# A change to a kernel

A Trainium2 kernel in raw Bass. Each change is traced through the code before it is run; then its result is given, and at the end why.

## The inputs

From the reference program:

~~~python
D_MODEL = 1024
BATCH = 1
SEQ = 256
DEPTH = 2
GRID_W = 64
Q_BLOCK = 128
EPS = 1e-6
A_HEADS = 8
A_KV_HEADS = 2
A_GROUP = A_HEADS // A_KV_HEADS
A_HEAD_DIM = 64
AXIAL_THETA = 10000.0
B_HEADS = 8
B_QK_DIM = 32
B_V_DIM = 2 * B_QK_DIM
B_ROT_DIM = B_QK_DIM // 4
ROPE_THETA = 500000.0
C_HEADS = 8
C_Q_RANK = 384
C_KV_RANK = 256
C_NOPE_DIM = 64
C_ROPE_DIM = 32
C_V_DIM = 64
MLA_THETA = 10000.0
N_BRANCH = 3
BRANCH_W = 512
D_FF = 4 * D_MODEL
A_Q_W = A_HEADS * A_HEAD_DIM
A_KV_W = A_KV_HEADS * A_HEAD_DIM
B_QK_W = B_HEADS * 2 * B_QK_DIM
B_V_W = B_HEADS * B_V_DIM
GATE_W = N_BRANCH * D_MODEL
IN_SIZES = (A_Q_W, A_KV_W, A_KV_W, B_QK_W, B_QK_W, B_V_W, C_Q_RANK, C_KV_RANK, C_ROPE_DIM, GATE_W)
IN_COLS = A_Q_W + 2 * A_KV_W + 2 * B_QK_W + B_V_W + C_Q_RANK + C_KV_RANK + C_ROPE_DIM + GATE_W
D_POOL = D_MODEL // 2
POOL_WINDOWS = (2, 4, 8, 16)
N_POOL_GROUPS = len(POOL_WINDOWS)
POOL_GROUP = D_POOL // N_POOL_GROUPS
D_ATTN = D_MODEL // 2
HEAD_DIM = 64
TOP_K = 2
def setup_inputs(seed=0):
    out = dict(first_inputs(seed))
    for name, value in second_inputs(seed + 1).items():
        if name != "x":
            out[name + "_2"] = value
    return out
def setup_inputs(seed=0):
    import zlib
    import numpy as np
    out = dict(_drawn_inputs(seed))
    spreads = {}
    factors = {'a_q_norm': 8.0, 'a_k_norm': 8.0, 'b_subln': 3.457, 'c_q_norm': 8.0, 'c_kv_norm': 8.0}
    for name, (base, spread) in spreads.items():
        noise = np.random.default_rng([zlib.crc32(name.encode()), seed]).standard_normal(out[name].shape)
        drawn = base * np.exp(spread * noise) if base else spread * noise
        out[name] = __import__('jax').numpy.asarray(drawn.astype(out[name].dtype))
    for name, factor in factors.items():
        out[name] = (out[name] * factor).astype(out[name].dtype)
    return out
~~~

## The kernel

This version passes the check below. Parts that the changes do not touch are left out, as marked.

~~~python
import math
from contextlib import ExitStack
import concourse.bass as bass
import numpy as np
from concourse import mybir
F32 = mybir.dt.float32
F32R = mybir.dt.float32r
U32 = mybir.dt.uint32
ALU = mybir.AluOpType
ACT = mybir.ActivationFunctionType
AX = mybir.AxisListType
D, S, DEPTH, GRID_W, EPS = 1024, 256, 2, 64, 1e-6
P = 128
NTOK = S // P
KD = D // P
A_HEADS, A_KV, A_DIM = 8, 2, 64
B_HEADS, B_QK, B_ROT = 8, 32, 8
C_HEADS, C_QRANK, C_KVRANK, C_NOPE, C_ROPE, C_V = 8, 384, 256, 64, 32, 64
C_DIM = C_NOPE + C_ROPE
HV = 64
HEADS = 8
YW = HEADS * HV
NBR = 3
D_FF, D_FF2, D_FFE, NEXP = 4096, 2816, 3584, 8
POOL_WINDOWS = (2, 4, 8, 16)
PATTERNS = ((128, 1), (512, 4), (2048, 16))
W = 512
OA_Q, OA_K, OA_V = 0, 512, 640
OB_Q, OB_K, OB_V = 768, 1280, 1792
OC_Q, OC_KV, OC_KR = 2304, 2688, 2944
MIX_W = 2976
GATE_W = NBR * D
# ... lines 33 to 41 left out
ROPE_W = 2 * (64 + B_ROT + C_ROPE)
TAB_W = P + NTOK * ROPE_W + P
BIG_W = 2 * NTOK * S + NTOK * len(POOL_WINDOWS) * S + 2 * P
def rope_rows(pos, dim, theta):
    inv = np.float32(theta) ** (-np.arange(0, dim, 2, dtype=np.float32) / np.float32(dim))
    ang = pos.astype(np.float32)[:, None] * inv[None, :].astype(np.float32)
    c, s = np.cos(ang), np.sin(ang)
    return np.concatenate([c, c], 1), np.concatenate([-s, s], 1)
def make_tables():
# ... lines 51 to 55 left out
    iota = np.tile(np.arange(P), (P, 1))
    small = np.concatenate([np.eye(P), rope, iota], 1).astype(np.float32)
    d = t[:, None] - t[None, :]
    count = sum(((d >= 0) & (d % dil == 0) & (d <= win)).astype(np.float32) for win, dil in PATTERNS)
# ... lines 60 to 68 left out
    return small, big
def columns(w, rows, c0, width, k0=0, per=4):
    for k in range(0, rows, per * P):
        n = min(per * P, rows - k) // P
        yield (lambda r, k=k, n=n: w(r, k0 + k, n * P, c0, width).rearrange("(c p) n -> p c n", p=P), n, width)
def at_layer(w, rows):
    flat = w.rearrange("l r n -> (l r) n")
    def get(layer, k, n, c0, width):
        if isinstance(layer, int):
            return flat[layer * rows + k:layer * rows + k + n, c0:c0 + width]
        return flat[bass.ds(layer * rows + k, n), c0:c0 + width]
    return get
def ffn_steps(groups, gated):
    up = ("gate", "up") if gated else ("up",)
    for g in range(groups + 1):
        for n, kind in enumerate(up):
            if g < groups:
                yield kind, g, 0
                if n == 0 and g:
                    yield "turn", g - 1, 0
                yield kind, g, 1
# ... lines 90 to 92 left out
            if g:
                if gated:
                    yield "down", g - 1, n
                else:
                    yield "down", g - 1, 0
                    yield "down", g - 1, 1
FF1_STEPS = list(ffn_steps(D_FF // W, False))
FF2_STEPS = list(ffn_steps(-(-D_FF2 // W), True))
FFE_STEPS = list(ffn_steps(D_FFE // W, True))
TILE_STEPS = ("gate", "up", "down")
def ffn_tiles(steps, gate, up, down, hidden):
    for kind, g, k in steps:
        w = min(W, hidden - g * W)
        if kind in ("gate", "up"):
            yield from columns(gate if kind == "gate" else up, D // 2, g * W, w, k0=k * D // 2)
        elif kind == "down":
            yield from columns(down, w, k * W, W, k0=g * W)
RAW, RAW_E, SPLIT = 3, 6, 2
CREDIT = {"lo": RAW, "used": SPLIT, "fA": NTOK, "fB": NTOK, "fC": NTOK, "xn": 1, "fG": 1}
TURNS1 = [("ln1", 4), ("cc", 4), ("qa", 2), ("ka", 2), ("qb", 2), ("kb", 2), ("pa", 8), ("pb", 8),
          ("qc", 4), ("kc", 4), ("pc", 8), ("y", 6), ("mrg", 4), ("ln2", 4), ("ff", 16)]
TURNS2 = [("mix", 4), ("dt", 2), ("q2", 2), ("k2", 2), ("p2", 8), ("y2", 4), ("ffn", 4), ("ff", 12)]
TURNS3 = TURNS2[:-1] + [("rt", 1), ("place", 1)]
TURNSE = [("take", 2), ("give", 1), ("ff", 7)]
def starts(turns):
    out, at = {}, 0
    for name, n in turns:
        out[name] = at
        at += n
    return out, at
STEP_LAYER1 = 68
STEP_EXPERT = 3
PLAIN = ("qa", "ka", "qb", "kb", "pa", "pb", "qc", "kc", "pc", "q2", "k2", "p2", "rt", "place",
         "give")
def rises(tiles, turns, a, b, c, norms, powers, banks, branches, preps=0, relu=0):
    return dict(fG=0, lo=tiles, used=tiles, hi=tiles, tp=starts(turns)[1],
                th=sum(n for name, n in turns if name not in PLAIN), fA=NTOK * a, fB=NTOK * b, fC=NTOK * c, xn=NTOK * norms, pw=powers, sb=banks, br=branches, prep=preps, relu=relu)
R1 = rises(72, TURNS1, 20, 13, 1, 2, 10, 32, 3, 4, 16)
RF = rises(0, [], 0, 0, 0, 1, 2, 0, 0)
R2 = rises(49, TURNS2, 16, 4, 1, 2, 8, 8, 1)
R3 = rises(13, TURNS3, 4, 3, 0, 2, 8, 8, 1)
RE = rises(42, TURNSE, 0, 0, 1, 0, 0, 0, 0)
RE.update(fA=7, fB=7, fG=4)
class Span:
    def __init__(self, turns, rise, base, turn=0, tiles=(), ring=RAW, first=0):
        self.start, self.turn, self.rise, self.base = starts(turns)[0], turn, rise, base
        self.tiles, self.ring, self.first = tiles, ring, first
    def value(self, fixed, rise):
        return self.turn * rise + fixed if rise else fixed
    def at(self, name, k):
        return self.value(self.base[name] + CREDIT.get(name, 0) + k, self.rise[name])
    def bank(self, k):
        return (self.base["tp"] + k) % 2
    def empty(self, k):
        return self.value((self.base["tp"] + k) // 2 + 1, self.rise["tp"] // 2)
    def turned(self, k):
        return self.value((self.base["tp"] + k) // 2 + 2, self.rise["tp"] // 2)
    def landed(self, j):
        return self.value(16 * ((self.tile(j) - self.first) // self.ring + 1), 16 * (self.rise["lo"] // self.ring))
    def buffer(self, j):
        return (self.tile(j) - self.first) % self.ring
    def tile(self, j):
        return self.base["lo"] + j
def after(base, rise, rounds=1):
    return {k: base[k] + rise[k] * rounds for k in rise}
BASE1 = {k: 0 for k in R1}
BASEF = after(BASE1, R1, DEPTH)
BASE2 = after(BASEF, RF)
BASE3 = after(BASE2, R2)
BASEE = after(BASE3, R3)
def build(nc, a, out):
    ctx = ExitStack()
    with ctx:
        def sb(name, shape, dt=F32):
            return ctx.enter_context(nc.sbuf_tensor(name, shape, dt))
        def sem(name):
            return ctx.enter_context(nc.semaphore(name))
        x_sb = sb("x_res", [P, NTOK, D])
        hT = sb("hT", [P, 2, 16, S], F32R)
        work = sb("work", [P, 20288])
        raw = sb("raw", [P, RAW, 4 * W])
        whi = sb("w_high", [P, SPLIT, 4 * W], F32R)
        wlo = sb("w_low", [P, SPLIT, 4 * W], F32R)
        gains = sb("gains", [P, G2_W])
        tab = sb("tables", [P, TAB_W])
        probs = sb("probs", [P, 4, NTOK, S])
        probsT = sb("probsT", [P, 2, NTOK, S])
        scr = sb("scratch", [P, W])
        negmax = sb("negmax", [P, 32, NTOK])
        rowsum = sb("rowsum", [P, 32, NTOK])
        rinv = sb("rinv", [P, 32, NTOK])
        meansq = sb("meansq", [P, 2, 16])
        rstd = sb("rstd", [P, 2, 16])
        neghalf = sb("neghalf", [P, 16])
        lam = sb("lam", [P, 8])
# ... lines 188 to 196 left out
        psum = ctx.enter_context(nc.psum_tensor("acc", [P, 8, W], F32))
        SETS = {"A": (0, 1), "B": (2, 3), "C": (4, 5)}
        TB = (6, 7)
        def region(at, *shape):
            n = int(np.prod(shape))
            v = work[:, at:at + n]
            return v if len(shape) == 1 else v.rearrange("p (a b) -> p a b", a=shape[0])
# ... lines 204 to 218 left out
        count = big[:, 0:NTOK * S].rearrange("p (a b) -> p a b", a=NTOK)
# ... lines 220 to 234 left out
        s_hi, s_lo, s_used = sem("w_high_ready"), sem("w_low_ready"), sem("w_tile_used")
# ... lines 236 to 257 left out
        WIN_W = [W] * 5 + [MIX_W - 5 * W] + [W] * 6
# ... lines 259 to 262 left out
        T_UQ = len(tiles1)
        UQ_W = (W, 256)
        for g in range(2):
            tiles1 += columns(uq, C_QRANK, g * W, UQ_W[g])
        T_UKV = len(tiles1)
        for g in range(2):
            tiles1 += columns(ukv, C_KVRANK, g * W, W, per=1)
        T_BR = len(tiles1)
# ... lines 271 to 273 left out
        T_OUT = len(tiles1)
        for h in range(2):
            tiles1 += columns(w_o, D, h * W, W)
        T_FF = len(tiles1)
        tiles1 += ffn_tiles(FF1_STEPS, None, ff1, ff2, D_FF)
        assert len(tiles1) == R1["lo"]
# ... lines 280 to 285 left out
        T_POOL = len(mixer2)
# ... lines 287 to 293 left out
        tiles3 = fix(mixer2, 1)
        assert len(tiles2) == R2["lo"] and len(tiles3) == R3["lo"], (len(tiles2), len(tiles3))
        wge, wue, wde = (at_layer(a[n].rearrange("m e r c -> (m e) r c"), r) for n, r in (
            ("moe_wg_2", D), ("moe_wu_2", D), ("moe_wd_2", D_FFE)))
        tilese = list(ffn_tiles(FFE_STEPS, wge, wue, wde, D_FFE))
        assert len(tilese) == RE["lo"]
        span1 = lambda r: Span(TURNS1, R1, BASE1, r, tiles1)
        spanf = Span([], RF, BASEF)
        span2 = Span(TURNS2, R2, BASE2, 0, tiles2)
        span3 = Span(TURNS3, R3, BASE3, 0, tiles3)
        spane = lambda r: Span(TURNSE, RE, BASEE, r, tilese, RAW_E, BASEE["lo"])
        spang = Span([], RF, BASEE)
        raws = [raw[:, b] for b in range(RAW)]
        raws_e = raws + [region(4 * W * b, 4 * W) for b in range(RAW_E - RAW)]
        def raw_of(m, j):
            b = m.buffer(j)
            return (raws_e[b], s_rawe[b]) if m.ring == RAW_E else (raws[b], s_raw[b])
        def rounds(eng, body):
            eng.wait_ge(s_rounds, 1)
            with eng.Fori(0, NEXP) as e:
                n = eng.value_load(rounds_i[0:1, 0, bass.ds(e, 1)], min_val=1, max_val=2)
                before = eng.value_load(rounds_i[0:1, 1, bass.ds(e, 1)], min_val=0, max_val=2 * NEXP)
                with eng.Fori(0, n) as b:
                    body(spane(before + b), e)
        block = ctx.enter_context(nc.Block())
        @block.sync
        def _(sp):
            sp.sem_inc(s_lo, RAW)
            sp.sem_inc(s_xn, 1)
            sp.dma_start(x_sb[:], a["x"][0].rearrange("(i p) d -> p i d", p=P)).then_inc(s_in, 16)
            sp.dma_start(tab[:], a["tables"]).then_inc(s_in, 16)
            sp.dma_start(w_route[:], a["w_router_2"][0].rearrange("(c p) e -> p c e", p=P)).then_inc(s_wr, 16)
            def load(m, r, j0, j1):
                for j in range(j0, j1):
                    src, n, w = m.tiles[j]
                    buf, landed = raw_of(m, j)
                    sp.wait_ge(s_lo, m.at("lo", j + 1 - m.ring))
                    sp.dma_start(buf[:, 0:n * w].rearrange("p (c n) -> p c n", c=n), src(r)).then_inc(landed, 16)
            def gain(cols, src, done):
                sp.dma_start(gains[:, cols[0]:cols[1]], src.partition_broadcast(P)).then_inc(done, 16)
            with sp.Fori(0, DEPTH) as r:
                m = span1(r)
                sp.wait_ge(s_xn, m.at("xn", 0))
                gain((0, G1_W), a["gains1"][bass.ds(r, 1), :].rearrange("a n -> (a n)"), s_gain)
                load(m, r, 0, len(tiles1))
            sp.wait_ge(s_xn, spanf.at("xn", 0))
            gain((2 * D, 3 * D), a["final_g"], s_gain2)
            gain((0, 2 * D), a["gains2"][0, 0:2 * D], s_gain2)
            sp.dma_start(big, a["big"]).then_inc(s_big, 16)
            load(span2, 0, 0, RAW)
            sp.wait_ge(s_xn, span2.at("xn", 0))
            gain((2 * D, 3 * D), a["gains2"][0, 2 * D:3 * D], s_gain2)
            load(span2, 0, RAW, T_FF2 + RAW)
            sp.wait_ge(s_xn, span3.at("xn", 0))
            gain((0, 3 * D), a["gains2"][1, :], s_gain2)
            load(span2, 0, T_FF2 + RAW, len(tiles2))
            load(span3, 0, 0, len(tiles3))
            sp.wait_ge(s_xn, spang.at("xn", 0))
            gain((0, D), a["final_norm_2"], s_gain2)
            rounds(sp, lambda m, e: load(m, e, 0, len(tilese)))
            sp.wait_ge(s_xn, spang.at("xn", NTOK))
            sp.dma_start(out[0].rearrange("(i p) d -> p i d", p=P), xn).then_inc(s_out, 16)
            sp.wait_ge(s_out, 16)
        @block.gpsimd
        def _(pool):
            nc.gpsimd.memset(neghalf[:], -0.5).then_inc(s_const, 1)
            nc.gpsimd.memset(meansq[:], 1.0).then_inc(s_const, 1)
            pool.wait_ge(s_const, 2)
            with pool.Fori(0, (BASEE["pw"] + RF["pw"]) // 2) as r:
                for b in range(2):
                    pool.wait_ge(s_pow_in, 2 * r + (b + 1))
                    nc.gpsimd.tensor_tensor(rstd[:, b], meansq[:, b], neghalf[:], ALU.pow).then_inc(s_pow, 1)
        @block.scalar
        def _(act):
            def high(m, j):
                t = m.tile(j)
                n, w = m.tiles[j][1:]
                buf, landed = raw_of(m, j)
                act.wait_ge(landed, m.landed(j))
                act.wait_ge(s_used, m.at("used", j + 1 - SPLIT))
                nc.scalar.activation(whi[:, t % SPLIT, 0:n * w], buf[:, 0:n * w], ACT.Copy)\
                  .then_inc(s_hi, 1)
            def ahead(m, j):
                if j + 1 < len(m.tiles):
                    high(m, j + 1)
            def turned_high(m, k, view, blocks, cols):
                b = m.bank(k)
                act.wait_ge(s_tp, m.at("tp", k + 1))
                src = psum[:, TB[b], 0:blocks * cols].rearrange("p (c t) -> p c t", c=blocks)
                nc.scalar.activation(view, src, ACT.Copy).then_inc(s_thi, 1)
            def normed_high(m, stage):
                for n in range(4):
                    i, c = n // 2, n % 2
                    turned_high(m, m.start[stage] + n, hT[:, 0, 4 * c:4 * c + 4, i * P:(i + 1) * P], 4, P)
            def plain_turn(m, k, dst, parts, blocks, cols, scale):
                b = m.bank(k)
                act.wait_ge(s_tp, m.at("tp", k + 1))
                src = psum[0:parts, TB[b], 0:blocks * cols].rearrange("p (c t) -> p c t", c=blocks)
                nc.scalar.activation(dst, src, ACT.Copy, scale=scale).then_inc(s_tf[b], 1)
            def softmax_exp(m, n):
                act.wait_ge(s_nm, m.at("sb", n + 1))
                for i in range(NTOK):
                    ins = nc.scalar.activation(probs[:, n % 4, i], psum[:, n % 4, i * S:(i + 1) * S], ACT.Exp,
                                               bias=negmax[:, n, i:i + 1], accum_out=rowsum[:, n, i:i + 1])
                ins.then_inc(s_pr, 1)
            def evac(m, key, j, dst, w, func=ACT.Copy):
                act.wait_ge(s_used, m.at("used", j + 1))
                for i in range(NTOK):
                    ins = nc.scalar.activation(dst(i), psum[:, SETS[key][i], 0:w], func)
                    ins.then_inc(s_free[key], 1)
            def ffn(m, steps, j, hidden, a0):
                use, turn, gated = a0, m.start["ff"], steps is not FF1_STEPS
                for kind, g, k in steps:
# ... lines 407 to 410 left out
                    elif kind in ("act_up", "act_gate"):
                        if kind == "act_gate":
                            evac(m, "A", j - 1, lambda i: ff_s[:, i, 0:w], w, ACT.Silu)
                        elif not gated:
                            act.wait_ge(s_used, m.at("used", j))
                            for i in range(NTOK):
                                nc.scalar.activation(ff_s[:, i, 0:w], psum[:, SETS["A"][i], 0:w], ACT.Relu)\
                                  .then_inc(s_relu, 1)
                        use += 1
                    elif kind == "turn":
                        c = 8 + 4 * (g % 2)
                        for i in range(NTOK):
                            turned_high(m, turn, hT[:, 0, c:c + w // P, i * P:(i + 1) * P], w // P, P)
                            turn += 1
            act.sem_inc(s_used, SPLIT)
            with act.Fori(0, DEPTH) as r:
                m = span1(r)
                high(m, 0)
                normed_high(m, "ln1")
                act.wait_ge(s_lam, r + 1)
                nc.scalar.activation(lam[:, 2:4], lam[:, 0:2], ACT.Exp).then_inc(s_lame, 1)
                for g in range(12):
                    ahead(m, 2 * g)
                    ahead(m, 2 * g + 1)
                    key, w = "AB"[g % 2], WIN_W[g]
                    if g < 6:
                        evac(m, key, 2 * g + 1, lambda i: mix[:, i, WIN_0[g]:WIN_0[g] + w], w)
                    else:
                        evac(m, key, 2 * g + 1, lambda i: gts[:, i, (g - 6) * W:(g - 5) * W], w, ACT.Sigmoid)
                for i in range(NTOK):
                    turned_high(m, m.start["cc"] + 2 * i, hT[:, 0, 0:3, i * P:(i + 1) * P], 3, P)
                    turned_high(m, m.start["cc"] + 2 * i + 1, hT[:, 0, 3:5, i * P:(i + 1) * P], 2, P)
                for g in range(2):
                    ahead(m, T_UQ + g)
                    evac(m, "AB"[g], T_UQ + g, lambda i: q_c[:, i, g * W:g * W + UQ_W[g]], UQ_W[g])
                for g in range(2):
                    ahead(m, T_UKV + 2 * g)
                    ahead(m, T_UKV + 2 * g + 1)
                    key = "AB"[g]
                    act.wait_ge(s_used, m.at("used", T_UKV + 2 * g + 2))
                    for i in range(NTOK):
                        src = psum[:, SETS[key][i], :].rearrange("p (h e) -> p h e", h=4)
                        kd = k_c[:, i].rearrange("p (h e) -> p h e", h=8)[:, 4 * g:4 * g + 4, 0:C_NOPE]
                        vd = v_c[:, i].rearrange("p (h e) -> p h e", h=8)[:, 4 * g:4 * g + 4, :]
                        nc.scalar.activation(kd, src[:, :, 0:C_NOPE], ACT.Copy)
                        nc.scalar.activation(vd, src[:, :, C_NOPE:], ACT.Copy).then_inc(s_free[key], 1)
                for i in range(NTOK):
                    plain_turn(m, m.start["qa"] + i, qT_a[:, :, i * P:(i + 1) * P], P, 4, P, A_DIM ** -0.5)
# ... lines 459 to 466 left out
                for h in range(B_HEADS + 1):
# ... lines 468 to 470 left out
                    if h:
                        b = m.bank(m.start["pb"] + h - 1)
                        act.wait_ge(s_tp, m.at("tp", m.start["pb"] + h))
                        nc.scalar.activation(probsT[:, (h - 1) % 2], psum[:, TB[b]].rearrange(
                            "p (c t) -> p c t", c=2), ACT.Copy).then_inc(s_tf[b], 1)
                for stage, dst, scale in (("qc", qT_c, C_DIM ** -0.5), ("kc", kT_c, 1.0)):
                    for n in range(4):
# ... lines 478 to 492 left out
            def mixer2_act(m):
# ... lines 494 to 506 left out
                for n in range(8):
                    act.wait_ge(s_nm, m.at("sb", n + 1))
                    for i in range(NTOK):
                        ins = nc.scalar.activation(probs[:, n % 4, i], probs[:, n % 4, i], ACT.Exp,
# ... lines 511 to 520 left out
            mixer2_act(span3)
            act.wait_ge(s_rt, 1)
            nc.scalar.activation(route[:, 24:26], route[:, 16:18], ACT.Exp).then_inc(s_rte, 1)
            def expert(m, e):
                high(m, 0)
                for n in range(2):
                    turned_high(m, m.start["take"] + n, hT[:, 0, 4 * n:4 * n + 4, 0:P], 4, P)
                plain_turn(m, m.start["give"], give, P, 2, P, 1.0)
                j, turn = 0, m.start["ff"]
                for kind, g, k in FFE_STEPS:
                    if kind in TILE_STEPS:
                        ahead(m, j)
                        j += 1
                        if kind == "down" and g == D_FFE // W - 1:
                            act.wait_ge(s_used, m.at("used", j))
                            nc.scalar.activation(y_e[:, k * W:(k + 1) * W], psum[:, 2 + k], ACT.Copy)\
                              .then_inc(s_free["C"], 1)
                    elif kind == "act_gate":
                        act.wait_ge(s_used, m.at("used", j))
                        nc.scalar.activation(ff_s[:, 0], psum[:, 0], ACT.Silu).then_inc(s_free["A"], 1)
                    elif kind == "turn":
                        c = 8 + 4 * (g % 2)
                        turned_high(m, turn, hT[:, 0, c:c + 4, 0:P], 4, P)
                        turn += 1
            rounds(act, expert)
        @block.vector
        def _(dve):
            chain = {"base": 0, "n": 0, "rise": 0}
            powers = [0]
            def link(m, ins):
                chain["n"] += 1
                ins.then_inc(s_step, 1)
                fixed = chain["base"] + chain["n"]
                dve.wait_ge(s_step, m.turn * chain["rise"] + fixed if chain["rise"] else fixed)
            def low(m, j):
                t = m.tile(j)
                n, w = m.tiles[j][1:]
                hi = whi[:, t % SPLIT, 0:n * w].bitcast(F32)
                dve.wait_ge(s_hi, m.at("hi", j + 1))
                nc.vector.tensor_tensor(wlo[:, t % SPLIT, 0:n * w], raw_of(m, j)[0][:, 0:n * w], hi, ALU.subtract)\
                  .then_inc(s_lo, 1)
            def ahead(m, j):
                if j + 1 < len(m.tiles):
                    low(m, j + 1)
            split_turns = [0]
            def turned_low(m, k, chunks, cols, blocks, width):
                b = m.bank(k)
                split_turns[0] += 1
                dve.wait_ge(s_thi, m.at("th", split_turns[0]))
                src = psum[:, TB[b], 0:blocks * width].rearrange("p (c t) -> p c t", c=blocks)
                nc.vector.tensor_tensor(hT[:, 1, chunks, cols], src, hT[:, 0, chunks, cols].bitcast(F32),
                                        ALU.subtract).then_inc(s_tf[b], 1)
            def quarter_low(m, stage):
                for n in range(4):
                    i, c = n // 2, n % 2
                    turned_low(m, m.start[stage] + n, slice(4 * c, 4 * c + 4), slice(i * P, (i + 1) * P), 4, P)
            def slot(m):
                return meansq[:, (m.base["pw"] + powers[0]) % 2]
            def power(m, ins):
                r = rstd[:, (m.base["pw"] + powers[0]) % 2]
                powers[0] += 1
                ins.then_inc(s_pow_in, 1)
                dve.wait_ge(s_pow, m.at("pw", powers[0]))
                return r
            def rms(m, src, gain, dst, junk, n, part=None):
                r = power(m, nc.vector.tensor_tensor_reduce(out=junk, in0=src, in1=src, scale=1.0 / n, scalar=EPS,
                                                            op0=ALU.mult, op1=ALU.add, accum_out=slot(m)[:, 0:1]))
                return nc.vector.scalar_tensor_tensor(out=dst, in0=src, scalar=r[:, 0:1], in1=gain,
                                                      op0=ALU.mult, op1=ALU.mult)
            def norm(m, g0, dst):
                for i in range(NTOK):
                    rms(m, x_sb[:, i], gains[:, g0:g0 + D], dst[:, i], xn[:, i], D).then_inc(s_xn, 1)
            def over(v, h):
                return v.unsqueeze(1).broadcast_to([P, h, v.shape[-1]])
            def each(v, n):
                return v.unsqueeze(2).broadcast_to([P, v.shape[-1], n])
            def heads(v, h):
                return v.rearrange("p (h e) -> p h e", h=h)
            def rotate(m, src, dst, cos, sin, axes, u, v):
# ... lines 600 to 614 left out
                return u, v
            def accumulate(m, key, use, half, j):
                dve.wait_ge(s_used, m.at("used", j + 1))
                for i in range(NTOK):
                    xs = x_sb[:, i, half * W:(half + 1) * W]
                    nc.vector.tensor_tensor(xs, psum[:, SETS[key][i]], xs, ALU.add).then_inc(s_free[key], 1)
                dve.wait_ge(s_free[key], m.at("f" + key, NTOK * (use + 1)))
            def ffn(m, steps, j, hidden, a0):
                use, turn, gated = a0, m.start["ff"], steps is not FF1_STEPS
                relu = 0
                for kind, g, k in steps:
# ... lines 626 to 631 left out
                    elif kind == "act_up":
                        dve.wait_ge(s_used, m.at("used", j))
                        for i in range(NTOK):
                            ps = psum[:, SETS["A"][i], 0:w]
# ... lines 636 to 649 left out
            def row_max(m, n):
                dve.wait_ge(s_sc, m.at("sb", n + 1))
                nc.vector.tensor_reduce(negmax[:, n], psum[:, n % 4].rearrange("p (i k) -> p i k", i=NTOK),
                                        AX.X, ALU.max, negate=True).then_inc(s_nm, 1)
            def turned_probs(m, k, h):
                b = m.bank(k)
                dve.wait_ge(s_tp, m.at("tp", k + 1))
                nc.vector.tensor_copy(probsT[:, h % 2], psum[:, TB[b]].rearrange("p (c t) -> p c t", c=2))\
                  .then_inc(s_tf[b], 1)
            def softmax_heads(m, n0, stage):
                for h in range(3):
                    row_max(m, n0 + h)
                for h in range(HEADS):
                    turned_probs(m, m.start[stage] + h, h)
                    if h + 3 < HEADS:
                        row_max(m, n0 + h + 3)
            def divide(m, n0, branch, dst):
                link(m, nc.vector.reciprocal(rinv[:, n0:n0 + HEADS], rowsum[:, n0:n0 + HEADS]))
                dve.wait_ge(s_o, m.at("br", branch + 1))
                for i in range(NTOK):
                    ins = nc.vector.tensor_tensor(heads(dst(i), HEADS), heads(psum[:, SETS["C"][i]], HEADS),
                                                  each(rinv[:, n0:n0 + HEADS, i], HV), ALU.mult)
                ins.then_inc(s_y, 1)
            def table(i, at, w):
                return rope[:, i, at:at + w]
# ... lines 675 to 712 left out
            def prep_b(m, i):
                v = heads(mix[:, i, OB_Q:OB_V], 4 * B_HEADS)[:, :, 0:B_ROT]
                u, w = rotate(m, v, None, table(i, 128, 8), table(i, 136, 8), 1, scr[:, 0:256], scr[:, 256:512])
                ins = nc.vector.tensor_tensor(v, u, w, ALU.add)
                if i == NTOK - 1:
                    ins.then_inc(s_prep, 1)
                else:
                    link(m, ins)
            def prep_c(m):
                for i in range(NTOK):
                    cos, sin = table(i, 144, 32), table(i, 176, 32)
                    q = heads(q_c[:, i], C_HEADS)[:, :, C_NOPE:]
                    u, v = rotate(m, q, None, cos, sin, 1, scr[:, 0:256], scr[:, 256:512])
                    link(m, nc.vector.tensor_tensor(q, u, v, ALU.add))
                    k = heads(mix[:, i, OC_KR:MIX_W], 1)
                    u, v = rotate(m, k, None, cos, sin, 1, scr[:, 0:256], scr[:, 256:512])
                    link(m, nc.vector.tensor_tensor(k, u, v, ALU.add))
                    ins = nc.vector.tensor_copy(heads(k_c[:, i], C_HEADS)[:, :, C_NOPE:],
                                                over(mix[:, i, OC_KR:MIX_W], C_HEADS))
                ins.then_inc(s_prep, 1)
# ... lines 733 to 779 left out
            with dve.Fori(0, DEPTH) as r:
# ... lines 781 to 826 left out
                for n in range(NBR):
                    for h in range(2):
                        key, use = "AB"[h], 8 + n
                        ahead(m, T_BR + 2 * n + h)
                        dve.wait_ge(s_used, m.at("used", T_BR + 2 * n + h + 1))
                        for i in range(NTOK):
                            mg = merged[:, i, h * W:(h + 1) * W]
# ... lines 834 to 862 left out
            def mixer2(m, gains_in, ffn_gain_in):
# ... lines 864 to 874 left out
                def masked_max(n):
                    dve.wait_ge(s_sc, m.at("sb", n + 1))
                    link(m, nc.vector.tensor_tensor(probs[:, n % 4], psum[:, n % 4].rearrange(
                        "p (i k) -> p i k", i=NTOK), mask, ALU.add))
                    nc.vector.tensor_reduce(negmax[:, n], probs[:, n % 4], AX.X, ALU.max, negate=True)\
                      .then_inc(s_nm, 1)
                def counted(n):
                    dve.wait_ge(s_pr, m.at("sb", n + 1))
                    for i in range(NTOK):
                        ins = nc.vector.tensor_tensor_reduce(
                            out=probs[:, n % 4, i], in0=probs[:, n % 4, i], in1=count[:, i], scale=1.0, scalar=0.0,
                            op0=ALU.mult, op1=ALU.add, accum_out=rowsum[:, n, i:i + 1])
                    ins.then_inc(s_pw, 1)
# ... lines 888 to 897 left out
                divide(m, 0, 0, lambda i: o_2[:, i])
                dve.wait_ge(s_y, YS + 1 if m is span2 else YS + 2)
                for i in range(NTOK):
                    rms(m, z_2[:, i], gains[:, G2["pool"][0]:G2["pool"][1]], z_2[:, i], scr[:], W)
# ... lines 902 to 911 left out
            YS = DEPTH * NBR
# ... lines 913 to 966 left out
            def expert(m, e):
                chain["n"] = split_turns[0] = 0
                column = lambda v: v[:, bass.ds(e, 1), :].rearrange("p a i -> p (a i)")
                nc.vector.tensor_copy(gate_c[:], column(gate_e))
                link(m, nc.vector.tensor_copy(place_c[:], column(place_e)))
                link(m, nc.vector.tensor_scalar(place_c[:], place_c[:], -float(P), None, ALU.add))
                for i in range(NTOK):
                    ins = nc.vector.tensor_scalar(sel[:, i], iota, place_c[:, i:i + 1], None, ALU.is_equal)
                ins.then_inc(s_sel, 1)
                for i in range(NTOK):
                    ins = nc.vector.tensor_scalar(sel_w[:, i], iota, place_c[:, i:i + 1], gate_c[:, i:i + 1],
                                                  ALU.is_equal, ALU.mult)
                ins.then_inc(s_sel, 1)
                link(m, nc.vector.tensor_copy(column(place_e), place_c[:]))
                low(m, 0)
                for n in range(2):
                    turned_low(m, m.start["take"] + n, slice(4 * n, 4 * n + 4), slice(0, P), 4, P)
                j, turn = 0, m.start["ff"]
                for kind, g, k in FFE_STEPS:
                    if kind in TILE_STEPS:
                        ahead(m, j)
                        j += 1
                    elif kind == "act_up":
                        dve.wait_ge(s_used, m.at("used", j))
                        nc.vector.tensor_tensor(ff_a[:, 0], psum[:, 1], ff_s[:, 0], ALU.mult)\
                          .then_inc(s_free["B"], 1)
                    elif kind == "turn":
                        c = 8 + 4 * (g % 2)
                        turned_low(m, turn, slice(c, c + 4), slice(0, P), 4, P)
                        turn += 1
                for half in range(2):
                    dve.wait_ge(s_back, m.turn * 2 + (half + 1))
                    for i in range(NTOK):
                        xs = x_sb[:, i, half * W:(half + 1) * W]
                        nc.vector.tensor_tensor(xs, psum[:, SETS["C"][i]], xs, ALU.add).then_inc(s_given, 1)
                dve.wait_ge(s_given, m.at("fG", 4))
                assert chain["n"] == STEP_EXPERT, chain
# ... lines 1004 to 1009 left out
        def _(pe):
            for key in "ABC":
                pe.sem_inc(s_free[key], NTOK)
            for b in range(2):
                pe.sem_inc(s_tf[b], 1)
            pe.sem_inc(s_given, 1)
            pe.wait_ge(s_in, 32)
            def turn(m, k, blocks):
                b = m.bank(k)
                pe.wait_ge(s_tf[b], m.empty(k))
                for n, src in enumerate(blocks):
                    c = src.shape[-1]
                    ins = nc.tensor.transpose(psum[0:c, TB[b], n * P:(n + 1) * P], src, ident)
                ins.then_inc(s_tp, 1)
            def turned(m, k0, n):
                for k in range(max(k0, k0 + n - 2), k0 + n):
                    pe.wait_ge(s_tf[m.bank(k)], m.turned(k))
            def parts(v, n, w=P):
                return [v[:, k * w:(k + 1) * w] for k in range(n)]
            def free(m, key, use):
                pe.wait_ge(s_free[key], m.at("f" + key, NTOK * use))
            def group(m, j, ntiles, key, use, chunk=0, per=4):
                free(m, key, use)
                for k in range(ntiles):
                    product(m, j + k, key, chunk + per * k, k == 0, k == ntiles - 1)
            def product(m, j, key, chunk, first, last):
                t, (_, n, w) = m.tile(j) % SPLIT, m.tiles[j]
                pe.wait_ge(s_lo, m.at("lo", j + 1))
                for i in range(NTOK):
                    o = psum[:, SETS[key][i], 0:w]
                    for c in range(n):
                        hh, hl = (hT[:, k, chunk + c, i * P:(i + 1) * P] for k in range(2))
                        wh, wl = (t_[:, t, c * w:(c + 1) * w] for t_ in (whi, wlo))
                        nc.tensor.matmul(o, hh, wh, start=first and c == 0, stop=False)
                        nc.tensor.matmul(o, hh, wl, start=False, stop=False)
                        ins = nc.tensor.matmul(o, hl, wh, start=False, stop=last and c == n - 1)
                ins.then_inc(s_used, 1)
            def norm_turns(m, stage):
                for i in range(NTOK):
                    pe.wait_ge(s_xn, m.at("xn", {"ln1": 0, "mix": 0}.get(stage, NTOK) + i + 1))
                    for c in range(2):
                        turn(m, m.start[stage] + 2 * i + c, parts(xn[:, i, c * W:(c + 1) * W], 4))
                turned(m, m.start[stage], 4)
            def scores(m, n, q, k):
                if n >= 4:
                    pe.wait_ge(s_pr, m.at("sb", n - 3))
                for i in range(NTOK):
                    ins = nc.tensor.matmul(psum[:, n % 4, i * S:(i + 1) * S], q[:, i * P:(i + 1) * P], k,
                                           start=True, stop=True)
                ins.then_inc(s_sc, 1)
            def probs_turn(m, k, n):
                turn(m, k, [probs[:, n % 4, i, kb * P:(kb + 1) * P] for kb in range(2) for i in range(NTOK)])
            def values(m, k, h, v, done):
                pe.wait_ge(s_tf[m.bank(k)], m.turned(k))
                for i in range(NTOK):
                    for kb in range(2):
                        ins = nc.tensor.matmul(psum[:, SETS["C"][i], h * HV:(h + 1) * HV],
                                               probsT[:, h % 2, kb, i * P:(i + 1) * P], v(kb),
                                               start=kb == 0, stop=kb == 1)
                if done:
                    ins.then_inc(s_o, 1)
            def attend(m, n0, stage, q, k, v, per, ready):
# ... lines 1072 to 1083 left out
                values(m, m.start[stage] + HEADS - 1, HEADS - 1, v(HEADS - 1), True)
            def ffn(m, steps, j, hidden, a0, b0, c0):
                use, turns = a0, m.start["ff"]
                last = -(-hidden // W) - 1
# ... lines 1088 to 1172 left out
            def mixer2(m, n):
# ... lines 1174 to 1179 left out
                for t in range(2):
                    b = m.bank(m.start["dt"] + t)
                    pe.wait_ge(s_tf[b], m.empty(m.start["dt"] + t))
                    for g in range(2):
                        for i in range(NTOK):
                            c = (2 * t + g) * P
                            ins = nc.tensor.matmul(psum[:, TB[b], g * S:(g + 1) * S], mix2[:, i, c:c + P],
                                                   poolT[:, i, 2 * t + g], start=i == 0, stop=i == 1)
                    ins.then_inc(s_tp, 1)
                turned(m, m.start["dt"], 2)
                pe.wait_ge(s_lo, m.at("lo", T_POOL + 1))
                w_buf = m.tile(T_POOL) % SPLIT
                for i in range(NTOK):
                    for g in range(4):
                        o = psum[:, SETS["A"][i], g * P:(g + 1) * P]
                        hh, hl = (hT[:, k, 8 + g, i * P:(i + 1) * P] for k in range(2))
                        wh, wl = (t_[:, w_buf, g * P:(g + 1) * P] for t_ in (whi, wlo))
                        nc.tensor.matmul(o, hh, wh, start=True, stop=False)
                        nc.tensor.matmul(o, hh, wl, start=False, stop=False)
                        ins = nc.tensor.matmul(o, hl, wh, start=False, stop=True)
                ins.then_inc(s_used, 1)
                for stage, o in (("q2", W), ("k2", 2 * W)):
                    for i in range(NTOK):
                        turn(m, m.start[stage] + i, parts(mix2[:, i, o:], 4))
                turned(m, m.start["q2"], 4)
                for key, use in (("A", 3), ("B", 2), ("C", 0)):
                    free(m, key, use)
                hp = lambda h: slice(64 * (h % 2), 64 * (h % 2) + 64)
                attend(m, 0, "p2", lambda h, b: qT_2[hp(h), h // 2], lambda h, b: kT_2[hp(h), h // 2],
                       lambda h: lambda kb: mix2[:, kb, 3 * W + HV * h:3 * W + HV * (h + 1)],
                       1, lambda h: (s_pw, DEPTH * B_HEADS + n * HEADS + h + 1))
                pe.wait_ge(s_mrg, DEPTH + n + 1)
                for i in range(NTOK):
# ... lines 1213 to 1221 left out
            m = span3
            b = m.bank(m.start["rt"])
            pe.wait_ge(s_wr, 16)
            pe.wait_ge(s_tf[b], m.empty(m.start["rt"]))
            for i in range(NTOK):
                for c in range(KD):
                    for k in range(2):
                        ins = nc.tensor.matmul(psum[:, TB[b], i * NEXP:(i + 1) * NEXP],
                                               hT[:, k, c, i * P:(i + 1) * P].bitcast(F32), w_route[:, c],
                                               start=c == 0 and k == 0, stop=c == KD - 1 and k == 1)
            ins.then_inc(s_tp, 1)
            b = m.bank(m.start["place"])
            pe.wait_ge(s_member, 1)
            pe.wait_ge(s_tf[b], m.empty(m.start["place"]))
            for n, terms in enumerate((((earlier, 0),), ((ones, 0), (earlier, 1)), ((ones, 0), (ones, 1)))):
                for k, (before, i) in enumerate(terms):
                    ins = nc.tensor.matmul(psum[:, TB[b], n * NEXP:(n + 1) * NEXP], before, member[:, i],
                                           start=k == 0, stop=k == len(terms) - 1)
            ins.then_inc(s_tp, 1)
            def slots(m, j, bank, chunk, first, last):
                t, (_, n, w) = m.tile(j) % SPLIT, m.tiles[j]
                pe.wait_ge(s_lo, m.at("lo", j + 1))
                for c in range(n):
                    hh, hl = (hT[:, k, chunk + c, 0:P] for k in range(2))
                    wh, wl = (t_[:, t, c * w:(c + 1) * w] for t_ in (whi, wlo))
                    nc.tensor.matmul(psum[:, bank], hh, wh, start=first and c == 0, stop=False)
                    nc.tensor.matmul(psum[:, bank], hh, wl, start=False, stop=False)
                    ins = nc.tensor.matmul(psum[:, bank], hl, wh, start=False, stop=last and c == n - 1)
                ins.then_inc(s_used, 1)
            def expert(m, e):
                pe.wait_ge(s_sel, m.turn * 2 + 1)
                for n in range(2):
                    b = m.bank(m.start["take"] + n)
                    pe.wait_ge(s_tf[b], m.empty(m.start["take"] + n))
                    for c in range(4):
                        f = (4 * n + c) * P
                        for i in range(NTOK):
                            ins = nc.tensor.matmul(psum[:, TB[b], c * P:(c + 1) * P], xn[:, i, f:f + P], sel[:, i],
                                                   start=i == 0, stop=i == NTOK - 1)
                    ins.then_inc(s_tp, 1)
                pe.wait_ge(s_sel, m.turn * 2 + 2)
                turn(m, m.start["give"], [sel_w[:, i] for i in range(NTOK)])
                turned(m, m.start["take"], 2)
                j, turns, last = 0, m.start["ff"], D_FFE // W - 1
                for kind, g, k in FFE_STEPS:
                    if kind in ("gate", "up"):
                        if k == 0:
                            key = "AB"[kind == "up"]
                            pe.wait_ge(s_free[key], m.at("f" + key, g))
                        slots(m, j, int(kind == "up"), 4 * k, k == 0, k == 1)
                        j += 1
                    elif kind == "turn":
                        pe.wait_ge(s_free["B"], m.at("fB", g + 1))
                        turn(m, turns, parts(ff_a[:, 0], 4))
                        turns += 1
                    elif kind == "down":
                        if g == 0 and k == 0:
                            pe.wait_ge(s_free["C"], m.at("fC", 0))
                        if k == 0:
                            pe.wait_ge(s_tf[m.bank(turns - 1)], m.turned(turns - 1))
                        slots(m, j, 2 + k, 8 + 4 * (g % 2), g == 0, g == last)
                        j += 1
                pe.wait_ge(s_tf[m.bank(m.start["give"])], m.turned(m.start["give"]))
                for half in range(2):
                    pe.wait_ge(s_free["C"], m.at("fC", half + 1))
                    pe.wait_ge(s_given, m.at("fG", 2 * half))
                    for i in range(NTOK):
                        ins = nc.tensor.matmul(psum[:, SETS["C"][i]], give[:, i], y_e[:, half * W:(half + 1) * W],
                                               start=True, stop=True)
                    ins.then_inc(s_back, 1)
            rounds(pe, expert)
DIRECT = ["x", "w_in", "c_w_uq", "c_w_ukv", "w_branch", "w_out", "w_ff1", "w_ff2", "final_g", "w_in_2", "w_pool_2",
          "w_out_2", "ffn_wg_2", "ffn_wu_2", "ffn_wd_2", "w_router_2", "moe_wg_2", "moe_wu_2", "moe_wd_2",
          "final_norm_2"]
def kernel(**inputs):
# ... lines 1297 to 1308 left out
    args = {n: nc.dram_tensor(f"in_{n}", v.shape, mybir.dt.from_np(v.dtype), kind="ExternalInput").ap()
            for n, v in arrays.items()}
    out = nc.dram_tensor("out_0", (1, S, D), F32, kind="ExternalOutput").ap()
# ... lines 1312 to 1315 left out
~~~

## The check

Each version is built for the chip and then run in the instruction-level simulator with its race detector on. The run must end, and the outputs must be finite and agree with the reference within bounds. A version can fail by a data race, a semaphore race, a deadlock, NaN or inf, wrong values, a read of memory that it has not written, or a refusal by the build. The simulator fills memory that was never written with NaN and refuses most reads of bytes that still belong to an earlier tile.

## Change 1, to the kernel above

~~~diff
--- before.py
+++ after.py
@@ -107,7 +107,12 @@
             yield from columns(gate if kind == "gate" else up, D // 2, g * W, w, k0=k * D // 2)
         elif kind == "down":
             yield from columns(down, w, k * W, W, k0=g * W)
+def halves(n):
+    if n == 1:
+        return [(0, 0, 1, 2)]
+    return [(0, 0, -(-n // 2), 1), (1, -(-n // 2), n, 1)]
 RAW, RAW_E, SPLIT = 3, 6, 2
+HALVED = ("lo", "hi", "used")
 CREDIT = {"lo": RAW, "used": SPLIT, "fA": NTOK, "fB": NTOK, "fC": NTOK, "xn": 1, "fG": 1}
 TURNS1 = [("ln1", 4), ("cc", 4), ("qa", 2), ("ka", 2), ("qb", 2), ("kb", 2), ("pa", 8), ("pb", 8),
           ("qc", 4), ("kc", 4), ("pc", 8), ("y", 6), ("mrg", 4), ("ln2", 4), ("ff", 16)]
@@ -139,8 +144,9 @@
         self.tiles, self.ring, self.first = tiles, ring, first
     def value(self, fixed, rise):
         return self.turn * rise + fixed if rise else fixed
-    def at(self, name, k):
-        return self.value(self.base[name] + CREDIT.get(name, 0) + k, self.rise[name])
+    def at(self, name, k, part=0):
+        n = 2 if name in HALVED else 1
+        return self.value(n * (self.base[name] + CREDIT.get(name, 0) + k) + part, n * self.rise[name])
     def bank(self, k):
         return (self.base["tp"] + k) % 2
     def empty(self, k):
@@ -171,8 +177,8 @@
         hT = sb("hT", [P, 2, 16, S], F32R)
         work = sb("work", [P, 20288])
         raw = sb("raw", [P, RAW, 4 * W])
-        whi = sb("w_high", [P, SPLIT, 4 * W], F32R)
-        wlo = sb("w_low", [P, SPLIT, 4 * W], F32R)
+        whi = sb("w_high", [P, SPLIT, 2, 2 * W], F32R)
+        wlo = sb("w_low", [P, SPLIT, 2, 2 * W], F32R)
         gains = sb("gains", [P, G2_W])
         tab = sb("tables", [P, TAB_W])
         probs = sb("probs", [P, 4, NTOK, S])
@@ -318,7 +324,7 @@
         block = ctx.enter_context(nc.Block())
         @block.sync
         def _(sp):
-            sp.sem_inc(s_lo, RAW)
+            sp.sem_inc(s_lo, 2 * RAW)
             sp.sem_inc(s_xn, 1)
             sp.dma_start(x_sb[:], a["x"][0].rearrange("(i p) d -> p i d", p=P)).then_inc(s_in, 16)
             sp.dma_start(tab[:], a["tables"]).then_inc(s_in, 16)
@@ -370,9 +376,10 @@
                 n, w = m.tiles[j][1:]
                 buf, landed = raw_of(m, j)
                 act.wait_ge(landed, m.landed(j))
-                act.wait_ge(s_used, m.at("used", j + 1 - SPLIT))
-                nc.scalar.activation(whi[:, t % SPLIT, 0:n * w], buf[:, 0:n * w], ACT.Copy)\
-                  .then_inc(s_hi, 1)
+                for half, c0, c1, count in halves(n):
+                    act.wait_ge(s_used, m.at("used", j - SPLIT, half + count))
+                    nc.scalar.activation(whi[:, t % SPLIT, half, 0:(c1 - c0) * w], buf[:, c0 * w:c1 * w], ACT.Copy)\
+                      .then_inc(s_hi, count)
             def ahead(m, j):
                 if j + 1 < len(m.tiles):
                     high(m, j + 1)
@@ -422,7 +429,7 @@
                         for i in range(NTOK):
                             turned_high(m, turn, hT[:, 0, c:c + w // P, i * P:(i + 1) * P], w // P, P)
                             turn += 1
-            act.sem_inc(s_used, SPLIT)
+            act.sem_inc(s_used, 2 * SPLIT)
             with act.Fori(0, DEPTH) as r:
                 m = span1(r)
                 high(m, 0)
@@ -555,10 +562,11 @@
             def low(m, j):
                 t = m.tile(j)
                 n, w = m.tiles[j][1:]
-                hi = whi[:, t % SPLIT, 0:n * w].bitcast(F32)
-                dve.wait_ge(s_hi, m.at("hi", j + 1))
-                nc.vector.tensor_tensor(wlo[:, t % SPLIT, 0:n * w], raw_of(m, j)[0][:, 0:n * w], hi, ALU.subtract)\
-                  .then_inc(s_lo, 1)
+                for half, c0, c1, count in halves(n):
+                    dve.wait_ge(s_hi, m.at("hi", j, half + count))
+                    hi, lo = (t_[:, t % SPLIT, half, 0:(c1 - c0) * w] for t_ in (whi, wlo))
+                    nc.vector.tensor_tensor(lo, raw_of(m, j)[0][:, c0 * w:c1 * w], hi.bitcast(F32), ALU.subtract)\
+                      .then_inc(s_lo, count)
             def ahead(m, j):
                 if j + 1 < len(m.tiles):
                     low(m, j + 1)
@@ -1034,16 +1042,17 @@
                     product(m, j + k, key, chunk + per * k, k == 0, k == ntiles - 1)
             def product(m, j, key, chunk, first, last):
                 t, (_, n, w) = m.tile(j) % SPLIT, m.tiles[j]
-                pe.wait_ge(s_lo, m.at("lo", j + 1))
-                for i in range(NTOK):
-                    o = psum[:, SETS[key][i], 0:w]
-                    for c in range(n):
-                        hh, hl = (hT[:, k, chunk + c, i * P:(i + 1) * P] for k in range(2))
-                        wh, wl = (t_[:, t, c * w:(c + 1) * w] for t_ in (whi, wlo))
-                        nc.tensor.matmul(o, hh, wh, start=first and c == 0, stop=False)
-                        nc.tensor.matmul(o, hh, wl, start=False, stop=False)
-                        ins = nc.tensor.matmul(o, hl, wh, start=False, stop=last and c == n - 1)
-                ins.then_inc(s_used, 1)
+                for half, c0, c1, count in halves(n):
+                    pe.wait_ge(s_lo, m.at("lo", j, half + count))
+                    for i in range(NTOK):
+                        o = psum[:, SETS[key][i], 0:w]
+                        for c in range(c0, c1):
+                            hh, hl = (hT[:, k, chunk + c, i * P:(i + 1) * P] for k in range(2))
+                            wh, wl = (t_[:, t, half, (c - c0) * w:(c - c0 + 1) * w] for t_ in (whi, wlo))
+                            nc.tensor.matmul(o, hh, wh, start=first and c == 0, stop=False)
+                            nc.tensor.matmul(o, hh, wl, start=False, stop=False)
+                            ins = nc.tensor.matmul(o, hl, wh, start=False, stop=last and c == n - 1)
+                    ins.then_inc(s_used, count)
             def norm_turns(m, stage):
                 for i in range(NTOK):
                     pe.wait_ge(s_xn, m.at("xn", {"ln1": 0, "mix": 0}.get(stage, NTOK) + i + 1))
@@ -1193,11 +1202,11 @@
                     for g in range(4):
                         o = psum[:, SETS["A"][i], g * P:(g + 1) * P]
                         hh, hl = (hT[:, k, 8 + g, i * P:(i + 1) * P] for k in range(2))
-                        wh, wl = (t_[:, w_buf, g * P:(g + 1) * P] for t_ in (whi, wlo))
+                        wh, wl = (t_[:, w_buf, g // 2, g % 2 * P:(g % 2 + 1) * P] for t_ in (whi, wlo))
                         nc.tensor.matmul(o, hh, wh, start=True, stop=False)
                         nc.tensor.matmul(o, hh, wl, start=False, stop=False)
                         ins = nc.tensor.matmul(o, hl, wh, start=False, stop=True)
-                ins.then_inc(s_used, 1)
+                ins.then_inc(s_used, 2)
                 for stage, o in (("q2", W), ("k2", 2 * W)):
                     for i in range(NTOK):
                         turn(m, m.start[stage] + i, parts(mix2[:, i, o:], 4))
@@ -1240,14 +1249,15 @@
             ins.then_inc(s_tp, 1)
             def slots(m, j, bank, chunk, first, last):
                 t, (_, n, w) = m.tile(j) % SPLIT, m.tiles[j]
-                pe.wait_ge(s_lo, m.at("lo", j + 1))
-                for c in range(n):
-                    hh, hl = (hT[:, k, chunk + c, 0:P] for k in range(2))
-                    wh, wl = (t_[:, t, c * w:(c + 1) * w] for t_ in (whi, wlo))
-                    nc.tensor.matmul(psum[:, bank], hh, wh, start=first and c == 0, stop=False)
-                    nc.tensor.matmul(psum[:, bank], hh, wl, start=False, stop=False)
-                    ins = nc.tensor.matmul(psum[:, bank], hl, wh, start=False, stop=last and c == n - 1)
-                ins.then_inc(s_used, 1)
+                for half, c0, c1, count in halves(n):
+                    pe.wait_ge(s_lo, m.at("lo", j, half + count))
+                    for c in range(c0, c1):
+                        hh, hl = (hT[:, k, chunk + c, 0:P] for k in range(2))
+                        wh, wl = (t_[:, t, half, (c - c0) * w:(c - c0 + 1) * w] for t_ in (whi, wlo))
+                        nc.tensor.matmul(psum[:, bank], hh, wh, start=first and c == 0, stop=False)
+                        nc.tensor.matmul(psum[:, bank], hh, wl, start=False, stop=False)
+                        ins = nc.tensor.matmul(psum[:, bank], hl, wh, start=False, stop=last and c == n - 1)
+                    ins.then_inc(s_used, count)
             def expert(m, e):
                 pe.wait_ge(s_sel, m.turn * 2 + 1)
                 for n in range(2):
~~~

### Trace

1. The diff, hunk by hunk.
- `halves(n)` and `HALVED`: new module names. A tile of n chunks gives tuples (half, c0, c1, count).
- `Span.at`: doubles base, credit and rise for `lo`, `hi` and `used`, and adds `part`.
- `whi`, `wlo`: shape [P, 2, 4W] becomes [P, 2, 2, 2W].
- `sp.sem_inc(s_lo, 2 * RAW)` and `act.sem_inc(s_used, 2 * SPLIT)`: credits of 6 and 4.
- `high` (ScalarE): one activation per half, waits on `s_used`, increments `s_hi`.
- `low` (VectorE): one subtract per half, waits on `s_hi`, increments `s_lo`.
- `product` and `slots` (TensorE): one run per half, wait on `s_lo`, increment `s_used`.
- `mixer2` pool weights: new index `g // 2, g % 2 * P`, and `s_used` rises by 2.

2. Shapes. `halves(4)` is (0,0,2,1),(1,2,4,1). `halves(3)` is (0,0,2,1),(1,2,3,1). `halves(2)` is (0,0,1,1),(1,1,2,1). `halves(1)` is (0,0,1,2). The largest part is two chunks of w = 512, which is 1024 = 2W elements, exactly the new last dimension. Total bytes are unchanged. Every tile adds 2 to each of the three semaphores, whatever n is. The down tiles of the short final group (2816 - 5*512 = 256 rows) have n = 2, `c_w_uq` has n = 3, and `c_w_ukv` with `per=1` has n = 1, so all four cases occur or are covered.

3. The waits of `high`. Write T = base + j. The wait is 2*(base + 2 + j - 2) + half + count = 2T + half + count, with 4 of that being credit.
- T = 0: half 0 waits for 1, half 1 for 2. The credit of 4 meets both.
- T = 1: 3 and 4, also met by the credit.
- T = 2: 5 and 6, so one PE increment and then two, that is, half 0 and then half 1 of tile 0.
- General T: half 0 needs 2(T-2)+1 PE increments, which covers the first half of T-2.
The slot `t % SPLIT` is shared with exactly T-2, and half 0 is a separate region from half 1. Is the first half of T-2 free when its first increment lands? `product` runs both tokens over c0..c1 before `ins.then_inc(s_used, count)`, and the Trainium skill's TensorE page says MATMULs complete in program order. Yes.

4. Mixed chunk counts. If T-2 has n = 1, PE adds 2 at once after its only part, so 2T+1 and 2T+2 are met together and both regions are free. If T has n = 1, its single wait is 2T + 0 + 2, that is, all of T-2. If T-2 has n = 3 and T has n = 1 the same holds. Nothing is released early.

5. `s_hi` and `low`. `hi` has no credit, so the wait is 2T + half + count, and T = 0 gives 1 and 2. ScalarE adds 1 after each half, or 2 for n = 1, as a strict FIFO. The read of `raw` is covered because `high` waited on `landed` before its first increment. Can `low` overwrite a `wlo` half that PE still reads? The `s_hi` value implies that `high` passed its `s_used` wait for the same half of T-2, so that read is over. Can `high` overwrite `whi` while `low` of T-2 still reads it? PE's use of that half followed `s_lo`, which followed that read. Closed by the chain.

6. `s_lo` on PE and SP. PE waits for 2*(base + 3 + j) + half + count; minus the credit of 6 this is 2T + half + count, and T = 0 gives 7 then 8. SP waits for `m.at("lo", j + 1 - m.ring)` = 2*(T + 4 - ring).
- Ring 3: 2T + 2, which is 2(T - 2) VectorE increments after the credit, so tiles 0..T-3 are split completely, and T-3 is the last user of that raw slot.
- Ring 6: 2T - 4, which leaves 2(T - 5), so tiles 0..T-6 are split.
Can the credit and the VectorE increments stand in for each other? VectorE can raise `s_lo` only after data from a DMA that SP issues after `sp.sem_inc(s_lo, 2 * RAW)`. The wait for 7 therefore means credit plus one half. For `s_used`, ScalarE adds its credit before its first `high`, and PE depends on that.

7. Turns. `value` gives turn * n * rise + fixed. Layer 1 adds 2*72 = 144 per semaphore against a rise of 144. An expert round adds 2*42 = 84 against 84. Both tile counts are even, so `t % SPLIT` stays constant over turns. `landed` and `buffer` use `tile` directly and stay in tiles, matching DMA increments that did not change.

8. Other waiters. `evac` waits for `m.at("used", j + 1)`, now 2*(base + 2 + j + 1), both halves of tile j. `act_up` and `accumulate` go through `at` as well, so they scale. The producers in the left-out parts of `ffn`, `combine`, `attend` and `mixer2` are not visible; the visible producers `product`, `slots` and the pool block are all updated.

9. Accumulation. In `product` the order becomes i=0 half 0, i=1 half 0, i=0 half 1, i=1 half 1. Does the start of i=1 clear i=0's open sum? `SETS[key]` gives different banks to i = 0 and 1, and the Trainium skill's PSUM page limits the clearing to one bank. `start` is true only for c == 0 and `stop` only for c == n-1, with c still counted over the whole tile. The weight index `(c - c0) * w` runs 0, w in each half, and `raw` is read at `c0 * w`, so values match. `slots` uses one bank and is the same.

10. Pool tile. The read takes group g at half g // 2, offset g % 2 * 128. With n = 4 and w = 128, `high` writes chunks 0 and 1 to half 0 at 0 and 128, chunks 2 and 3 to half 1. These agree. The line that builds this tile is left out; four 128-row groups are what `chunk 8 + g` against `g * P` points to. The wait `T_POOL + 1` covers both halves, and `then_inc(s_used, 2)` after the last matmul keeps the total.

11. Deadlock. ScalarE in `ahead(m, j)` still needs tile j-1 fully used at the end, as its former single wait did, and reaches the first part earlier. VectorE needs the two `s_hi` steps, which ScalarE issues in `high`, each behind its own wait on `s_used`. PE waits on half 1 only after issuing half 0, and VectorE's half 1 does not depend on PE finishing tile T, only T-2. No cycle forms.

12. Operands and names. The activation and the subtract take [P, up to 1024] slices, with start partitions equal; `hi.bitcast(F32)` is on a dense slice. `count` in `high` and `low` is local and does not hide the `count` used in `counted`. The increment by 2 on a compute instruction is new. The Trainium skill's overview says compute semaphores step by 1, while its DMA counterpart steps by 16; whether the builder refuses a 2 is not settled by any printed line. This is the remaining doubt.

13. Forecast. The riskiest access is `whi` half 0 of T written while PE still works on half 1 of T-2. The wait `m.at("used", j - SPLIT, half + count)` with the separate half regions closes it. No race, deadlock or wrong index follows from the printed lines; the leading possible fault is a refusal of the increment by 2. A pass is expected.

Verdict before the run: it passes the check (chance of passing: 82 in 100).

### Result

The version passed the check.

## Why change 1 passed

A near version failed with a data race:

~~~text
RaceCondition: Single-core race (core 0)
WRITE(w_high) without proper synchronization with prior op READ(w_high) which is DVE instruction #37, but this WRITE is only synchronized with DVE instructions through #36.
Prior Instruction I-3528 : DVE TensorTensor wait:S[w_high_ready]>=R[DVE_tmp_3525] out=[dt.float32r@w_low_set+832:[[4096, 128], [1, 832]]] in=[dt.float32@raw_set+2880:[[6144, 128], [1, 832]], dt.float32@w_high_set+832:[[4096, 128], [1, 832]]] op=AluOpType.subtract  update:S[w_low_ready]++1
[cut]
~~~

From that version to this one (the hunks that bear on the fault; 2 others are left out):

~~~diff
--- before.py
+++ after.py
@@ -178,6 +178,6 @@
         work = sb("work", [P, 20288])
         raw = sb("raw", [P, RAW, 4 * W])
-        whi = sb("w_high", [P, SPLIT, 4 * W], F32R)
-        wlo = sb("w_low", [P, SPLIT, 4 * W], F32R)
+        whi = sb("w_high", [P, SPLIT, 2, 2 * W], F32R)
+        wlo = sb("w_low", [P, SPLIT, 2, 2 * W], F32R)
         gains = sb("gains", [P, G2_W])
         tab = sb("tables", [P, TAB_W])
@@ -379,6 +379,6 @@
                 for half, c0, c1, count in halves(n):
                     act.wait_ge(s_used, m.at("used", j - SPLIT, half + count))
-                    cols = slice(c0 * w, c1 * w)
-                    nc.scalar.activation(whi[:, t % SPLIT, cols], buf[:, cols], ACT.Copy).then_inc(s_hi, count)
+                    nc.scalar.activation(whi[:, t % SPLIT, half, 0:(c1 - c0) * w], buf[:, c0 * w:c1 * w], ACT.Copy)\
+                      .then_inc(s_hi, count)
             def ahead(m, j):
                 if j + 1 < len(m.tiles):
@@ -564,8 +564,8 @@
                 n, w = m.tiles[j][1:]
                 for half, c0, c1, count in halves(n):
-                    cols = slice(c0 * w, c1 * w)
                     dve.wait_ge(s_hi, m.at("hi", j, half + count))
-                    nc.vector.tensor_tensor(wlo[:, t % SPLIT, cols], raw_of(m, j)[0][:, cols],
-                                            whi[:, t % SPLIT, cols].bitcast(F32), ALU.subtract).then_inc(s_lo, count)
+                    hi, lo = (t_[:, t % SPLIT, half, 0:(c1 - c0) * w] for t_ in (whi, wlo))
+                    nc.vector.tensor_tensor(lo, raw_of(m, j)[0][:, c0 * w:c1 * w], hi.bitcast(F32), ALU.subtract)\
+                      .then_inc(s_lo, count)
             def ahead(m, j):
                 if j + 1 < len(m.tiles):
@@ -1049,5 +1049,5 @@
                         for c in range(c0, c1):
                             hh, hl = (hT[:, k, chunk + c, i * P:(i + 1) * P] for k in range(2))
-                            wh, wl = (t_[:, t, c * w:(c + 1) * w] for t_ in (whi, wlo))
+                            wh, wl = (t_[:, t, half, (c - c0) * w:(c - c0 + 1) * w] for t_ in (whi, wlo))
                             nc.tensor.matmul(o, hh, wh, start=first and c == 0, stop=False)
                             nc.tensor.matmul(o, hh, wl, start=False, stop=False)
~~~

The rule comes from the code. A wait that frees one half of tile T-2 is enough for half h of tile T only if that half overlaps no older part that the wait does not cover; this holds if half h of every tile in a slot lies in the same fixed place, apart from the other half. `whi = sb("w_high", [P, SPLIT, 2, 2 * W], F32R)` puts that boundary at 2W = 1024 elements.

The near version cut at `c0 * w` inside a flat 4W row, so the boundary moved with the tile's width. `WIN_W` contains MIX_W - 5*W = 416. Such a tile with four chunks has halves 0 to 832 and 832 to 1664, and a 512-wide tile has halves 0 to 1024 and 1024 to 2048.

The message's prior read at `w_high_set+832`, 832 long, is the second half of a 416-wide tile in slot 0. Its raw offset, 2880 = 2048 + 832, is buffer 1, which fits tile 10.

The write is not named. Likely it is half 0 of tile 12. Its wait, 25 less the credit of 4, needs 21 PE increments, that is, only the first half of tile 10. That orders it behind VectorE's first subtract of that tile (through #36), not the second (#37). The two overlap in 832 to 1024.

Here half 0 of tile 12 meets only half 0 of tile 10.

The trace in hindsight. The forecast was right. Step 3 decided it, with `half 0 is a separate region from half 1`, and step 13 names that access; step 5 closes the VectorE read through the same half's chain. 

One gap: step 4 mixes chunk counts but not widths, so the 416 against 512 case, where a flat layout breaks, was not computed.

Step 10 rested on the left-out line that builds the pool tile, and step 8 left the unseen producers open; the pass settles both for this check. Step 12's doubt, an increment by 2 on compute instructions, is settled for the build and the simulator. On a chip it is not run, and the Trainium skill's overview lists compute increments as 1.

To carry over. When a tile's release is split into parts, check that each part covers the same bytes for every width and chunk count that shares the slot, or that a part's wait covers all the older parts it overlaps.
